# A change to a kernel

A Trainium2 kernel in raw Bass. Each change is traced through the code before it is run; then its result is given, and at the end why.

## The inputs

From the reference program:

~~~python
D_MODEL = 1024
BATCH = 1
SEQ = 256
DEPTH = 1
N_META = 16
S5_WIDTH = D_MODEL // 2
S5_GROUP = 16
S5_GROUPS = S5_WIDTH // S5_GROUP
S5_STATE = 64
DT_MIN = 1e-3
DT_MAX = 1e-1
M_HEADS = 4
M_DK = D_MODEL // 8
M_DV = D_MODEL // 4
M_QK_WIDTH = M_HEADS * M_DK
M_V_WIDTH = M_HEADS * M_DV
M_CHUNK = 64
CONV_WIDTH = 4
D_FF = 4 * D_MODEL
ALPHA = (2.0 * DEPTH) ** 0.25
BETA = (8.0 * DEPTH) ** -0.25
LN_EPS = 1e-5
IN_SIZES = (S5_WIDTH, M_QK_WIDTH, M_QK_WIDTH, M_V_WIDTH, M_V_WIDTH, M_HEADS, M_HEADS, D_MODEL, D_MODEL)
IN_WIDTH = sum(IN_SIZES)
F_GATE_OFFSET = S5_WIDTH + 2 * M_QK_WIDTH + 2 * M_V_WIDTH + M_HEADS
MIX_WIDTH = D_MODEL
HEAD_DIM = 64
ATTN_WIDTH = MIX_WIDTH // 2
N_Q_HEADS = ATTN_WIDTH // HEAD_DIM
N_KV_HEADS = 2
KV_WIDTH = N_KV_HEADS * HEAD_DIM
TOK_WIDTH = MIX_WIDTH - ATTN_WIDTH
N_TOK_HEADS = TOK_WIDTH // HEAD_DIM
N_IN = ATTN_WIDTH + 2 * KV_WIDTH + 2 * TOK_WIDTH
CHUNK = 128
Q_BLOCK = 128
GRID_W = 64
ROPE_THETA = 10000.0
D_FF_2 = 2816
def setup_inputs(seed=0):
    out = dict(first_inputs(seed))
    for name, value in second_inputs(seed + 1).items():
        if name != "x":
            out[name + "_2"] = value
    return out
def setup_inputs(seed=0):
    import zlib
    import numpy as np
    out = dict(_drawn_inputs(seed))
    spreads = {}
    factors = {'qk_conv_b': 8.0,
     's5_lambda_re': 64.0,
     's5_lambda_im': 59.976,
     's5_log_dt': 61.296,
     's5_b_re': 64.0,
     's5_b_im': 64.0,
     's5_c_re': 64.0,
     's5_c_im': 64.0,
     'm_norm_g': 7.538,
     'b_up': 4.402,
     'b_ada_2': 3.815,
     'g_norm1_2': 3.943,
     'g_q_2': 8.0,
     'g_k_2': 8.0,
     'g_tok_v_2': 7.664,
     'b_s_2': 64.0,
     'g_attn_out_2': 5.027,
     'g_tok_out_2': 5.008,
     'g_norm2_2': 3.797,
     'b_conv_2': 8.0}
    for name, (base, spread) in spreads.items():
        noise = np.random.default_rng([zlib.crc32(name.encode()), seed]).standard_normal(out[name].shape)
        drawn = base * np.exp(spread * noise) if base else spread * noise
        out[name] = __import__('jax').numpy.asarray(drawn.astype(out[name].dtype))
    for name, factor in factors.items():
        out[name] = (out[name] * factor).astype(out[name].dtype)
    return out
~~~

## The kernel

This version passes the check below. Parts that the changes do not touch are left out, as marked.

~~~python
from contextlib import ExitStack
import concourse.bass as bass
from concourse import mybir
F32 = mybir.dt.float32
F32R = mybir.dt.float32r
ACT = mybir.ActivationFunctionType
ALU = mybir.AluOpType
AX = mybir.AxisListType
P = 128
D = 1024
KD = D // P
SEQ = 256
META = 16
TOK = SEQ + META
# ... lines 15 to 19 left out
NCK = TOK // STEP
MCK = META // STEP
HEADS, DK, DV = 4, 128, 256
DFF = 4 * D
KF = DFF // P
DFF2 = 2816
KF2 = DFF2 // P
QT = 4
AH = 8
HD = 64
NMOD = 6
# ... lines 31 to 40 left out
B_GS, B_O, B_GM = 20, 28, 36
B_GLU, B_MOUT, B_WO = 44, 52, 60
B_F1 = 68
B_IN2 = B_F1 + 2 * KF
B_OUT2 = B_IN2 + 14
# ... lines 46 to 50 left out
F1_BANKS = ((0, 1), (2, 3))
LOOP1_PAIR = 8
ADA_RING = 4
ADA_SHARE = (1, 1, 1, 1, 2, 2, 0, 0)
# ... lines 55 to 61 stand in the diff
    for name, n in (("lam_re", 16), ("lam_im", 16), ("log_dt", 16), ("power", 64), ("b_in", 44), ("conv_w", 32), ("conv_b", 8), ("s5_d", 16), ("ln0_g", 8), ("ln0_b", 8),
                    ("ln1_g", 8), ("ln1_b", 8), ("b_up", 32), ("ln2_g", 8), ("ln2_b", 8), ("m_norm_g", 8),
                    ("b_ada", 48), ("g_norm1", 8), ("g_q", 1),
                    ("g_k", 1), ("g_tok_v", 1), ("g_attn", 4), ("g_tok", 4), ("g_norm2", 8), ("conv2_w", 132),
                    ("conv2_b", 44), ("g_final", 8), ("c", 8)):
        COLS[name] = (at, n)
        at += n
    return at
NCOL = _layout_cols()
NLAM = 112
NGATE = 32 + HEADS
C_ID, C_ONE, C_BLK, C_ROT, C_SWAP, C_MASK, C_T = 0, 128, 256, 384, 512, 640, 768
C_ONE_ = C_T + NCK
NCONST = C_ONE_ + 1
def ada_rows(slot):
    at = (ADA_LOOP + 1) * KD
# ... lines 78 to 89 left out
class Steps:
    def __init__(self, eng, sem):
        self.eng, self.sem, self.n, self.at = eng, sem, 0, None
    def __call__(self, ins):
        ins.then_inc(self.sem, 1)
        self.n += 1
        self.eng.wait_ge(self.sem, self.n if self.at is None else self.at + self.n)
    def enter(self, i, per):
        self.base, self.per, self.at, self.n = self.n, per, i * per + self.n, 0
    def leave(self, turns):
        assert self.n == self.per, (self.n, self.per)
        self.n, self.at = self.base + turns * self.per, None
def two_blocks(nc: bass.Bass, A: dict, out: bass.AP):
    with ExitStack() as ctx:
        def sb(name, shape, dt=F32, scope=None):
            return (scope or ctx).enter_context(nc.sbuf_tensor(name, shape, dt))
        def sem(name):
            return ctx.enter_context(nc.semaphore(name))
# ... lines 108 to 113 left out
        cols = sb("cols", [P, NCOL])
        cst = sb("cst", [P, NCONST])
        hb = sb("hb", [P, 52])
        mod = sb("mod", [P, NMOD * KD])
        eps = sb("eps", [P, 3])
        sc = sb("silu_c", [P, KD])
        std = sb("std", [P, SEQ])
# ... lines 121 to 194 left out
        ada_acc = sb("ada_acc", [P, 3, D])
# ... lines 196 to 205 left out
        zv = sb("zv", [P, QT, SEQ])
# ... lines 207 to 209 left out
        ws = sb("ws", [P, AH, P])
        wst = sb("wst", [P, AH, P])
# ... lines 212 to 224 left out
        taps = sb("taps", [P, 3, 2, SEQ])
        ca, cb, cg = (taps[:, n] for n in range(3))
# ... lines 227 to 233 stand in the diff
        heads2 = cst[:, C_BLK:C_BLK + P:HD]
        ps = ctx.enter_context(nc.psum_tensor("ps", [P, 8, 512], F32))
# ... lines 236 to 238 left out
        S = {n: sem(n) for n in (
# ... lines 240 to 244 left out
            "u_ev", "qk_ev", "conv_done", "silu_done", "v_ev", "v_turned", "v_copied", "gs_ev", "o_ev", "gm_ev",
            "s5_in", "s5_free", "s5_x", "s5_y", "y_hi", "y_act", "y_lo",
# ... lines 247 to 253 stand in the diff
            "s_done", "max_done", "exp_done", "pt_done", "pt_copied", "o_done", "ao_done", "ao_turned",
            "branch_ms", "branch_std", "branch_hi", "branch_lo", "part_done", "y_sum",
            "ff2_a", "ff2_b", "ff2_ca", "ff2_cb", "ff2_silu", "ff2_g", "ff2_hi", "ff2_lo", "out_ready",
        )}
        NORM = {what: sem(f"r1_{what}") for what in ("sq", "var", "std", "h", "hi", "lo")}
        def norm(what, n=1):
            return NORM[what], n
        LN_BASE = {"var": (0, 1, 3), "std": (0, 1, 3, 5, 7), "rstd": (0, 0, 2, 4, 6), "norm": (0, 3, 4, 5),
                   "norm_act": (0, 0, 3, 6), "turned": (0, 8, 16, 24), "h": (0, 8, 16, 16), "hi": (0, 8, 16, 24), "lo": (0, 8, 16, 16)}
        LN = {what: sem(f"ln_{what}") for what in LN_BASE}
# ... lines 264 to 266 left out
        def col(name, n=0, rows_=P):
            return cols[0:rows_, COLS[name][0] + n:COLS[name][0] + n + 1]
# ... lines 269 to 271 left out
        ident = cst[:, C_ID:C_ID + P]
        ones = cst[:, C_ONE:C_ONE + P]
# ... lines 274 to 291 left out
        def up_bank(j):
            return 4 + (j + 1) % 2 if j else 7
        block = ctx.enter_context(nc.Block())
        @block.sync
        def _(sp):
# ... lines 297 to 299 left out
            sp.dma_start(cst[:, :], A["consts"]).then_inc(S["consts_landed"], 16)
# ... lines 301 to 319 left out
            def ada_in(n, t=0):
                if n >= ADA_RING:
                    sp.wait_ge(S["ada_used"], t + (n - ADA_RING + 1))
                sp.dma_start(ada_w[:, n % ADA_RING], A["w_ada"][t + n]).then_inc(ada_landed[n % ADA_RING], 16)
# ... lines 324 to 368 left out
        def _(pe):
            def evacuated(b):
# ... lines 371 to 373 left out
                for first, n, name in ((B_MOUT, 8, "mout_ev"), (B_GLU, 8, "glu_ev"),
                                       (B_GM, 8, "gm_ev"), (B_O, 8, "o_ev"), (B_GS, 8, "gs_ev"),
                                       (B_Q, 8, "qk_ev"), (B_V, 8, "v_ev"), (B_U, 4, "u_ev")):
                    if c >= first:
                        pe.wait_ge(S[name], c - first + 1)
# ... lines 379 to 595 left out
            def turn_normed(tag, ready):
                for t in range(NT):
                    for half in range(2):
                        pe.wait_ge(*ready[2 * t + half])
                        for m in (4 * half, 4 * half + 2, 4 * half + 1, 4 * half + 3):
                            bank, at = turned_at(tag, m)
# ... lines 602 to 611 left out
            def block(b, bank, name, value, t=0, h=xh, l=xl, first=META):
                if name:
                    pe.wait_ge(S[name], value)
                pe.wait_ge(*lo_made(b, t))
                k = 0
                for n in range(KD):
                    a, z = h[:, n, first:first + SEQ], l[:, n, first:first + SEQ]
                    w_hi, w_lo = (w[:, b % RING, n * P:(n + 1) * P] for w in (wh, wl))
                    for w, x in ((w_hi, a), (w_hi, z), (w_lo, a)):
# ... lines 621 to 634 stand in the diff
                rows_in(b, gh[:, j % 4, :], gl[:, j % 4, :], banks, first)
            first_blocks(B_F1, (up_bank(0), up_bank(1)), lambda n: ln("n1", "lo", n + 1))
# ... lines 637 to 656 stand in the diff
                mm = nc.tensor.matmul(ps[:, 1, 0:SEQ], ones, sq[:, m, :], start=(m == 0), stop=(m == KD - 1))
            mm.then_inc(NORM["var"], 1)
            pe.wait_ge(S["mixing_landed"], 64)
            for n in range(2):
                for q in range(4):
                    mm = nc.tensor.transpose(ps[:, 2 + n, q * P:(q + 1) * P], ws[:, 4 * n + q, :], ident)
                mm.then_inc(S["ws_turned"], 1)
            def turn_y(t):
                pe.wait_ge(*ln("n2", "hi", KD))
                for m in range(KD):
# ... lines 667 to 678 stand in the diff
                for m in range(QT):
                    mm = nc.tensor.transpose(ps[:, 2 + c, m * P:(m + 1) * P], zv[:, m, c * P:(c + 1) * P], ident)
                mm.then_inc(S["zv_turned"], 1)
            def mix_tokens(m):
                pe.wait_ge(S["zv_n"], NT)
                pe.wait_ge(S["y_copied"], 4)
                for c in range(NT):
                    for g in range(2):
                        o = ps[64 * g:64 * g + 64, 6 + m // 2, (m % 2) * SEQ + c * P:(m % 2) * SEQ + (c + 1) * P]
                        mm = nc.tensor.matmul(o, zvt[:, c, m * P + 64 * g:m * P + 64 * g + 64], wst[:, 2 * m + g, :],
# ... lines 689 to 706 left out
            def k_stat():
                pe.wait_ge(S["q_ev"], 1)
                nc.tensor.matmul(ps[:, 2, 0:SEQ], cst[:, C_BLK:C_BLK + P], qs[:, 0, :], start=True, stop=True).then_inc(S["q_stat"], 1)
# ... lines 710 to 744 left out
                        if t == 1:
                            mm.then_inc(S["s_done"], 1)
# ... lines 747 to 754 stand in the diff
                    for t in range(NT):
                        mm = nc.tensor.transpose(ps[:, 4 + h % 2, s * SEQ + t * P:s * SEQ + (t + 1) * P],
                                                 prob[:, h % 2, t, s * P:(s + 1) * P], ident)
                mm.then_inc(S["pt_done"], 1)
            def weigh_v(i):
# ... lines 760 to 767 left out
                for t in range(NT):
                    for n in range(2):
                        at = t * P + 64 * n
# ... lines 771 to 779 left out
            for b in range(B_IN2, B_OUT2):
# ... lines 781 to 792 left out
                elif n >= 2:
                    block(b, b % 2, *free)
                if n in (1, 2):
                    turn_y(n - 1)
# ... lines 797 to 808 stand in the diff
                if n == 10:
                    k_stat()
# ... lines 811 to 865 left out
            def triple(j, i=0):
                up2(j, i)
                rows_down(B_F2 + 3 * j + 1, j - 1, "ff2_lo", i * 4 + j, F2_BANKS, i * 12, first=(j == 1))
# ... lines 869 to 874 left out
            for j in range(KF2 - 4, KF2 - 2):
                triple(j)
# ... lines 877 to 886 stand in the diff
            step = Steps(act, act_step)
            act.dma_start(cols[:, 0:NLAM], A["cols"][:, 0:NLAM]).then_inc(S["lam_landed"], 16)
            act.dma_start(cols[:, NLAM:NCOL], A["cols"][:, NLAM:NCOL]).then_inc(S["cols_landed"], 16)
            def hi(b, t=0):
# ... lines 891 to 895 left out
                nc.scalar.activation(wh[:, b % RING], raw[:, b % RING], ACT.Identity).then_inc(hi_done, 1)
# ... lines 897 to 900 left out
            nc.scalar.activation(lnr[:, :, 0], lnr[:, :, 1], ACT.Sqrt).then_inc(LN["std"], 1)
# ... lines 902 to 904 left out
            for k in range(KD):
                act.wait_ge(LN["turned"], k + 1)
                nc.scalar.activation(res[:, k, :], ps[:, LN0_BANK[k], 0:TOK], ACT.Identity, bias=col("ln0_b", k),
                                     scale=col("ln0_g", k)).then_inc(LN["h"], 1)
            hi(2)
            hi(3)
            def growth():
                act.wait_ge(S["phase_done"], 1)
                nc.scalar.activation(tanh, sigma, ACT.Tanh, scale=0.5).then_inc(S["half_done"], 1)
                act.wait_ge(S["phase_done"], 2)
                nc.scalar.activation(expk, sigk, ACT.Exp).then_inc(S["half_done"], 1)
                nc.scalar.activation(sinh_, turns[:, 0, :], ACT.Sin, scale=HALF_TURN).then_inc(S["half_done"], 1)
                nc.scalar.activation(sink, turns, ACT.Sin, scale=2 * HALF_TURN).then_inc(S["half_done"], 1)
                nc.scalar.activation(cosk, aturns, ACT.Sin, scale=-2 * HALF_TURN, bias=half_pi).then_inc(S["half_done"], 1)
            def plain_c():
                act.wait_ge(S["gates_landed"], 64)
                act.wait_ge(S["c_cleared"], 2)
                for g in range(2):
                    r, hh = slice(64 * g, 64 * g + 64), slice(S5H * g, S5H * (g + 1))
                    nc.scalar.copy(cpr[r, :, 0, hh], s5m[r, 2]).then_inc(S["c_plain"], 1)
                    nc.scalar.copy(cpi[r, :, 0, hh], s5m[r, 3]).then_inc(S["c_plain"], 1)
            def tables():
                act.wait_ge(S["phase_done"], 3)
                nc.scalar.activation(tab[:, 1, :], tab[:, 1, :], ACT.Sin, scale=2 * HALF_TURN).then_inc(S["tables_done"], 1)
# ... lines 929 to 935 left out
            def toeplitz(half, q):
                act.wait_ge(S["c_cleared"], 3)
                taps = ps[32 * q:32 * q + 32, 4, 2 * P * half:2 * P * (half + 1)].rearrange("p (n r) -> p n r", n=2)
                for i in range(STEP):
                    a = 2 * S5H * i
                    nc.scalar.copy(toep[a:a + 2 * S5H, 8 * half + q:8 * half + 8:4, a:P], taps[:, :, 0:P - a]).then_inc(S["toep_done"], 1)
            def y4_copy(c):
                act.wait_ge(S["s5_y"], c + 1)
                nc.scalar.copy(y4[:, 4 * c:4 * c + 4, :], ps[:, 4, 0:SEQ].rearrange("p (s j) -> p s j", s=4)).then_inc(S["y4_ev"], 1)
            def gate_rows():
                act.wait_ge(S["gates_landed"], 64)
                for g in range(2):
# ... lines 948 to 950 left out
                    nc.scalar.copy(rows[:, 2 + g, :], ps[64 + 32 * g:64 + 32 * g + HEADS, 6, 0:TOK]).then_inc(S["gate_ev"], 1)
# ... lines 952 to 955 left out
            def evac(b):
# ... lines 957 to 959 left out
                p_ = ps[:, b % 2, 0:TOK]
# ... lines 961 to 963 left out
                elif b < B_Q:
# ... lines 965 to 967 left out
                    nc.scalar.activation(vr[:, e % 2, :], p_, ACT.Identity, bias=col("b_in", b)).then_inc(S["v_ev"], 1)
                elif b < B_GS:
# ... lines 970 to 972 left out
                    nc.scalar.activation(qkT[:, t, 3:], p_, ACT.Identity, bias=col("b_in", b)).then_inc(S["qk_ev"], 1)
                else:
                    first, dst, name = ((B_GS, tg_s, "gs_ev"), (B_O, tg_o, "o_ev"), (B_GM, tg_m, "gm_ev"))[(b - B_GS) // 8]
                    if first == B_O:
                        act.wait_ge(S["s5_y"], (SEQ * (b - B_O + 1) - 1) // (4 * (STEP + 1) * 2 * S5H) + 1)
                    nc.scalar.activation(dst[:, b - first, :], ps[:, b % 2, 0:SEQ], ACT.Tanh, bias=hb[:, b - B_GS:b - B_GS + 1],
                                         scale=0.5).then_inc(S[name], 1)
# ... lines 980 to 995 left out
            def num_copy(h, t):
                act.wait_ge(S["num_done"], NT * h + t + 1)
                nc.scalar.copy(hraw[:, t, h, :], ps[:, NUM_BANK[h], 0:DV + 1]).then_inc(S["num_copied"], 1)
            for b in range(B_U, B_GLU):
# ... lines 1000 to 1033 left out
                if b == SILU_AT[-1]:
                    nc.scalar.activation(sc[:, :], span("c"), ACT.Silu).then_inc(S["silu_c"], 1)
# ... lines 1036 to 1045 left out
            def gate_heads(m):
# ... lines 1047 to 1049 left out
                nc.scalar.activation(xh[:, m, META:TOK], tg_o[:, m, :], ACT.Identity, scale=col("m_norm_g", m)).then_inc(S["hm_hi"], 1)
                act.wait_ge(S["hm_hi"], m + 1)
                nc.scalar.activation(tg_o[:, m, :], tg_o[:, m, :], ACT.Identity, scale=col("m_norm_g", m)).then_inc(S["hm_f"], 1)
            for b in range(B_GLU, B_MOUT):
# ... lines 1054 to 1060 left out
                nc.scalar.activation(tz[:, j % 2, :], ps[:, b % 2, SEQ:2 * SEQ], ACT.Tanh, scale=0.5).then_inc(S["glu_t"], 1)
            gate_heads(KD - 1)
            def mix_hi(m):
                act.wait_ge(S["mout_ev"], m + 1)
                nc.scalar.activation(mh[:, m, :], tg_s[:, m, :], ACT.Identity).then_inc(S["mix_hi"], 1)
# ... lines 1066 to 1074 left out
            def token_norm(tag, banks, eps_col, b):
                def root(t):
                    act.wait_ge(*ln(tag, "var", t + 1))
                    nc.scalar.activation(tstd[:, t, 0:1], tmv[:, t, 1:2], ACT.Sqrt, bias=eps_col).then_inc(LN["std"], 1)
                def normed(t, half):
                    nc.scalar.activation(xn[:, t, half * 512:(half + 1) * 512], ps[:, banks[t][half], :], ACT.Identity,
                                         bias=tstd[:, t, 1:2], scale=tstd[:, t, 0:1]).then_inc(LN["norm_act"], 1)
# ... lines 1082 to 1091 left out
            def split(tag, dst, g_of, b_of):
                for m in range(KD):
                    bank, at = turned_at(tag, m)
# ... lines 1095 to 1101 left out
            act.dma_start(ws[:, :, :], A["w_s"]).then_inc(S["mixing_landed"], 16)
# ... lines 1103 to 1105 left out
            def relu_block(b, j, t=0, i=0):
                act.wait_ge(blk_done, t + (b + 1))
                if j >= 2:
                    act.wait_ge(S["f_lo"], i * 8 + (j - 1))
                bias = cols[:, bass.ds(i * 8 + (COLS["b_up"][0] + j), 1)]
                nc.scalar.activation(relu[:, j % 2, :], ps[:, up_bank(j), 0:SEQ], ACT.Relu, bias=bias).then_inc(S["f_relu"], 1)
                act.wait_ge(S["f_relu"], i * 8 + (j + 1))
                nc.scalar.activation(gh[:, j % 4, :], relu[:, j % 2, :], ACT.Square).then_inc(S["f_hi"], 1)
            hi(B_F1 + AHEAD)
            relu_block(B_F1, 0)
            def pair(j, i=0):
                b, t = B_F1 - 2 + 2 * j, i * 16
                hi(b + AHEAD, t)
                relu_block(b, j, t, i)
                hi(b + 1 + AHEAD, t)
            relu_block(B_F1 + 1, 1)
# ... lines 1122 to 1131 stand in the diff
                act.wait_ge(*ln("n2", "turned", turns_needed(m)))
                if m >= 2:
                    act.wait_ge(*norm("h", m - 1))
                nc.scalar.activation(sq[:, m, :], ps[:, bank, at:at + SEQ], ACT.Square, bias=col("ln2_b", m),
                                     scale=col("ln2_g", m)).then_inc(NORM["sq"], 1)
            def n2_out(m):
                bank, at = turned_at("n2", m)
                act.wait_ge(*norm("h", KD if m < 4 else m + 1))
                nc.scalar.activation(y[:, m, :], ps[:, bank, at:at + SEQ], ACT.Identity, bias=col("ln2_b", m),
                                     scale=col("ln2_g", m)).then_inc(LN["hi"], 1)
            act.wait_ge(*norm("var"))
            nc.scalar.activation(std[:, :], ps[:, 1, 0:SEQ], ACT.Sqrt, bias=eps[:, 2:3]).then_inc(NORM["std"], 1)
# ... lines 1144 to 1151 left out
            for n in range(2):
                act.wait_ge(S["ws_turned"], n + 1)
                nc.scalar.copy(wst[:, 4 * n:4 * n + 4, :].rearrange("p h q -> p (h q)"), ps[:, 2 + n, :]).then_inc(S["ws_copied"], 1)
# ... lines 1155 to 1165 left out
            def probt_copy(h):
# ... lines 1167 to 1169 left out
                nc.scalar.copy(probt[:, h % 2, :, :].rearrange("p s t -> p (s t)"), ps[:, 4 + h % 2, :]).then_inc(S["pt_copied"], 1)
            def zv_copy(c):
# ... lines 1172 to 1174 left out
                nc.scalar.copy(zvt[:, c, :], ps[:, 2 + c, :]).then_inc(S["zv_copied"], 1)
            def q_std(first):
                act.wait_ge(S["q_stat"], first + 3)
# ... lines 1178 to 1191 left out
            def row_bias(t):
                step(nc.scalar.activation(ss_bias[:, t:t + 1], ss[:, 2 * t:2 * t + 1], ACT.Identity, bias=eps[:, 2:3], scale=1.0 / D))
            def row_root(t):
                nc.scalar.activation(row_rstd[:, t:t + 1], ss[:, 2 * t + 1:2 * t + 2], ACT.Sqrt, bias=ss_bias[:, t:t + 1], scale=1.0 / D)\
                    .then_inc(LN["std"], 1)
            ROTATED = (2, 3)
            sums = [0]
            for b in range(B_IN2, B_OUT2):
                n = b - B_IN2
# ... lines 1201 to 1210 stand in the diff
                        .then_inc(S["zv_std"], 1)
                if n == 11:
# ... lines 1213 to 1217 left out
                if n == 12:
                    for m in range(QT):
                        nc.scalar.activation(mh[:, QT + m, :], zu[:, m, :], ACT.Identity, scale=col("g_tok", m)).then_inc(S["branch_hi"], 1)
# ... lines 1221 to 1229 left out
                p_ = ps[:, b % 2, 0:SEQ]
                if n < 2 * QT:
                    nc.scalar.activation((zv if n < QT else zu)[:, n % QT, :], p_, ACT.Gelu_apprx_tanh).then_inc(S["z_act"], 1)
                elif n == 2 * QT:
                    nc.scalar.copy(vv[:, :], p_).then_inc(S["v2_ev"], 1)
# ... lines 1235 to 1273 left out
            nc.scalar.activation(xn[:, 1, 512:1024], y_tm[:, 1, 512:1024], ACT.Identity, scale=row_rstd[:, 1:2]).then_inc(LN["norm_act"], 1)
            split("r2", tg_m, lambda m: gain[:, 1, m:m + 1], lambda m: mod[:, M_SH2 + m:M_SH2 + m + 1])
            act.wait_ge(S["mixed"], QT)
            act.dma_start(g_row, A["g_final"][None, :].to_broadcast([P, D])).then_inc(S["mixing_landed"], 16)
            def centre_taps(j, i, which, b=None):
                dst, bank, off = ((ca, 0, 0), (cb, 1, KF2))[which]
# ... lines 1280 to 1289 left out
            def high2(j, i):
                act.wait_ge(S["ff2_g"], i * 4 + (j + 1))
                nc.scalar.activation(gh[:, j % 4, :], cg[:, j % 2, :], ACT.Identity).then_inc(S["ff2_hi"], 1)
# ... lines 1293 to 1319 left out
            for half in range(2):
                act.wait_ge(S["row_mm"], half + 3)
                nc.scalar.activation(gate2[:, half * 512:(half + 1) * 512], ps[:, 6 + half, :], ACT.Identity, scale=float(D))\
                    .then_inc(S["row_ev"], 1)
# ... lines 1324 to 1329 left out
        def _(dve):
# ... lines 1331 to 1354 left out
            dve.wait_ge(LN["std"], 1)
# ... lines 1356 to 1360 left out
            def split(tag, src, first):
# ... lines 1362 to 1365 left out
                for m in range(KD):
                    dve.wait_ge(*ln(tag, "h", m + 1))
                    V.tensor_copy(xh[:, m, first:TOK], src[:, m, :]).then_inc(LN["hi"], 1)
# ... lines 1369 to 1510 left out
            def scan_out(c):
                r = rad[:, 4 * c:4 * c + 4, :].rearrange("p s j -> p (s j)")
                V.tensor_tensor_scan(zz[:, 0, :], r, sA[:, 0, :], 0.0, ALU.mult, ALU.add).then_inc(dve_step, 1)
                V.tensor_tensor_scan(zz[:, 1, :], r, sB[:, 0, :], 0.0, ALU.mult, ALU.add).then_inc(dve_step, 1)
# ... lines 1515 to 1561 left out
            for b in range(B_U, B_GLU):
# ... lines 1563 to 1590 left out
                if b == 41:
                    V.tensor_scalar(scaled_id[:, 0, :], ident, 4 * ALPHA, None, ALU.mult).then_inc(S["identities"], 1)
                    V.tensor_scalar(scaled_id[:, 1, :], ident, ALPHA, None, ALU.mult).then_inc(S["identities"], 1)
# ... lines 1594 to 1604 left out
            V.tensor_scalar(hsm[:, 1], hsm[:, 1], LN_EPS, None, ALU.add).then_inc(S["hvar"], 1)
# ... lines 1606 to 1626 left out
            for b in range(B_MOUT, B_WO):
# ... lines 1628 to 1633 left out
                V.tensor_tensor(tg_s[:, m, :], tg_s[:, m, :], tw[:, m % 2, :], ALU.add).then_inc(S["mout_ev"], 1)
# ... lines 1635 to 1637 left out
            def token_norm(tag, banks, quarter, block_end, b):
# ... lines 1639 to 1642 left out
                def rstd(t):
                    dve.wait_ge(*ln(tag, "std", t + 1))
# ... lines 1645 to 1664 left out
            def ada(n, acc_, t=0):
                k, acc = n % KD, ada_acc[:, acc_, :]
                dve.wait_ge(ada_landed[n % ADA_RING], t * (16 // ADA_RING) + 16 * (n // ADA_RING + 1))
                if k:
                    dve.wait_ge(S["ada_used"], t + n)
                w = ada_w[:, n % ADA_RING]
                if k == 0:
                    ins = V.tensor_scalar(acc, w, sc[:, 0:1], None, ALU.mult)
                else:
# ... lines 1674 to 1682 stand in the diff
                lo(B_F1 - 1 + 2 * j + AHEAD)
# ... lines 1684 to 1689 stand in the diff
                    b = B_F1 - 1 + 2 * (LOOP1_PAIR + q)
                    lo(b + AHEAD, i * 16)
                    lo(b + 1 + AHEAD, i * 16)
                    for _ in range(ADA_SHARE[q]):
# ... lines 1694 to 1701 stand in the diff
            token_norm("n2", F1_BANKS, 3, B_IN2, B_IN2 - 1 + AHEAD)
            for m in range(KD):
                bank, at = turned_at("n2", m)
                dve.wait_ge(*norm("sq", m + 1))
                V.tensor_scalar(tg_m[:, m, :], ps[:, bank, at:at + SEQ], gain[:, 2, m:m + 1], gain[:, 3, m:m + 1], ALU.mult, ALU.add)\
                    .then_inc(NORM["h"], 1)
            dve.wait_ge(*norm("std"))
            step(V.reciprocal(spread, std[:, :]))
            def r1_low(m):
                dve.wait_ge(*norm("hi", m + 1))
                V.scalar_tensor_tensor(xl[:, m, META:TOK], tg_m[:, m, :], mod[:, M_SH1 + m:M_SH1 + m + 1], xh[:, m, META:TOK].bitcast(F32),
                                       ALU.add, ALU.subtract).then_inc(NORM["lo"], 1)
# ... lines 1714 to 1739 left out
            def q_scales(first):
                dve.wait_ge(S["q_std"], first // 2 + 2)
# ... lines 1742 to 1761 left out
            def gated_part(q, t, bank, branch, dh):
                V.scalar_tensor_tensor(pieces[q % 2], ps[:, bank, :], branch_rstd[:, NT * branch + t:NT * branch + t + 1],
                                       gate1[:, dh * 512:(dh + 1) * 512], ALU.mult, ALU.mult).then_inc(S["part_done"], 1)
# ... lines 1765 to 1773 left out
            for n in range(B_OUT2 - B_IN2):
                if n == 10:
                    dve.wait_ge(S["b3_full"], reads[0] + 1)
                    bank3_read(V.tensor_copy(vtok[:, :, :].rearrange("p s e -> p (s e)"), ps[:, 3, 0:SEQ]))
                    for m in range(QT):
# ... lines 1779 to 1785 left out
                        V.tensor_tensor(zu[:, m, :], zu[:, m, :], zv[:, m, :], ALU.mult).then_inc(S["tok_done"], 1)
# ... lines 1787 to 1801 left out
                lo(B_IN2 + n + AHEAD)
                for r in ada_rows(n):
                    ada(r, 1)
                if n == 3:
# ... lines 1806 to 1815 stand in the diff
                    V.tensor_reduce(zms[:, c, :], sq[:, 2 * c:2 * c + 2, :].rearrange("p a (h e) -> p (a h) e", e=HD), AX.X, ALU.add)\
                        .then_inc(S["zv_ms"], 1)
                if n == 8:
                    dve.wait_ge(S["zv_std"], 1)
                    step(V.reciprocal(zms[:, :, :], zms[:, :, :]))
                    for c in range(NT):
# ... lines 1822 to 1830 stand in the diff
                if n in (2, 4):
                    dve.wait_ge(blk_done, b)
# ... lines 1833 to 1856 left out
            def row_reciprocal(tag, t):
                dve.wait_ge(*ln(tag, "std", t + 1))
# ... lines 1859 to 1881 left out
            def outer_taps(j, i, which):
                dst, bank, off = ((ca, 0, 0), (cb, 1, KF2))[which]
                done = S["ff2_cb" if which else "ff2_ca"]
# ... lines 1885 to 1887 left out
                V.scalar_tensor_tensor(dst[:, j % 2, 0:SEQ - 1], ps[:, bank, 1:SEQ], w2, dst[:, j % 2, 0:SEQ - 1], ALU.mult, ALU.add)\
                    .then_inc(done, 1)
# ... lines 1890 to 1900 left out
            for j in range(1, LOOP2_TRIPLE):
                triple(j)
# ... lines 1903 to 1911 stand in the diff
                    triple(LOOP2_TRIPLE + q, i)
            step.leave((KF2 - LOOP2_TRIPLE) // 4 - 1)
# ... lines 1914 to 1918 left out
            dve.wait_ge(S["row_ev"], 4)
            dve.wait_ge(S["mixing_landed"], 80)
            for t in range(NT):
                for half in range(2):
# ... lines 1923 to 1930 left out
                    V.tensor_tensor(z, z, f, ALU.add).then_inc(S["y_sum"], 1)
# ... lines 1932 to 1939 left out
        def _(pool):
# ... lines 1941 to 1963 left out
            def square_low(j, i=0):
                pool.wait_ge(S["f_relu"], i * 8 + (j + 1))
                G.tensor_tensor(relu2[:, j % 2, :], relu[:, j % 2, :], relu[:, j % 2, :], ALU.mult).then_inc(pool_step, 1)
                pool.wait_ge(pool_step, i * 8 + (j + 2))
                pool.wait_ge(S["f_hi"], i * 8 + (j + 1))
                G.tensor_tensor(gl[:, j % 4, :], relu2[:, j % 2, :], gh[:, j % 4, :].bitcast(F32), ALU.subtract).then_inc(S["f_lo"], 1)
# ... lines 1970 to 1991 left out
def _cols(v):
    return v.reshape(-1, P).T
def kernel(**inputs):
# ... lines 1995 to 1997 left out
    I = {k: np.asarray(v) for k, v in inputs.items()}
# ... lines 1999 to 2027 left out
    def states(v):
        return v.reshape((NS5, P) + v.shape[2:]).swapaxes(0, 1)
    twice = lambda v: np.concatenate([v, v])[:, None]
    vectors = {
        "b_in": _cols(b_main),
        "conv_w": np.concatenate([_cols(I["qk_conv_w"][0, n]) for n in range(4)], 1),
        "conv_b": _cols(I["qk_conv_b"][0]), "s5_d": np.concatenate([I["s5_d"][0].reshape(NS5, 2 * S5H).T, np.zeros((P - 2 * S5H, NS5), f)]),
        "ln0_g": _cols(I["ln0_g"]), "ln0_b": _cols(I["ln0_b"]),
        "ln1_g": _cols(I["ln1_g"][0]), "ln1_b": _cols(I["ln1_b"][0]), "b_up": _cols(I["b_up"][0]),
# ... lines 2037 to 2043 stand in the diff
        "conv2_b": _cols(I["b_conv_2"][0]), "g_final": _cols(I["g_final_2"]), "c": _cols(I["c_2"][0]),
    }
    vectors["power"] = np.tile(np.repeat(np.arange(1, STEP + 1), NS5).astype(f), (P, 1))
    cols = np.concatenate([vectors[n] for n in COLS], 1)
    s5_mats = np.stack([states(I["s5_b_re"][0]), states(I["s5_b_im"][0]),
                        states(I["s5_c_re"][0].transpose(0, 2, 1)), states(I["s5_c_im"][0].transpose(0, 2, 1))], 1)
    consts = np.zeros((P, NCONST), f)
    consts[:, C_ID:C_ID + P] = np.eye(P)
    consts[:, C_ONE:C_ONE + P] = 1.0 / D
# ... lines 2053 to 2070 left out
    arrays = {
        "x": I["x"], "meta_tokens": I["meta_tokens"], "w_stream": stream, "cols": cols, "consts": consts,
        "s5_mats": s5_mats, "sel": sel, "rope": rope,
# ... lines 2074 to 2080 stand in the diff
    }
    arrays = {k: np.ascontiguousarray(v) for k, v in arrays.items()}
    nc = bacc.Bacc("TRN2", target_bir_lowering=False, num_devices=1)
    A = {k: nc.dram_tensor(f"in_{k}", v.shape, mybir.dt.from_np(v.dtype), kind="ExternalInput").ap() for k, v in arrays.items()}
    out = nc.dram_tensor("out_0", (1, SEQ, D), F32, kind="ExternalOutput").ap()
# ... lines 2086 to 2088 left out
~~~

## The check

Each version is built for the chip and then run in the instruction-level simulator with its race detector on. The run must end, and the outputs must be finite and agree with the reference within bounds. A version can fail by a data race, a semaphore race, a deadlock, NaN or inf, wrong values, a read of memory that it has not written, or a refusal by the build. The simulator fills memory that was never written with NaN and refuses most reads of bytes that still belong to an earlier tile.

## Change 1, to the kernel above

~~~diff
--- before.py
+++ after.py
@@ -55,7 +55,8 @@
 ADA_LOOP = 3
 SP_LOOP = B_F1 + 20
 LOOP2_TRIPLE = 10
-M_SH1, M_SC1, M_GT1, M_SH2, M_SC2, M_GT2 = (n * KD for n in range(NMOD))
+M_GT1, M_SH1, M_SC1, M_SH2, M_SC2, M_GT2 = (n * KD for n in range(NMOD))
+MOD_ORDER = (2, 0, 1, 3, 4, 5)
 COLS = {}
 def _layout_cols():
     at = 0
@@ -227,7 +228,7 @@
         flat = lambda t: t.rearrange("p a b -> p (a b)")
         y_tm = flat(res[:, :, :])[:, 0:NT * D].rearrange("p (t d) -> p t d", t=NT)
         gate1 = taps[:, 0:2].rearrange("p a b t -> p (a b t)")
-        gate2, g_row, diag = flat(zv[:, :, :]), flat(wst[:, :, :]), flat(ws[:, :, :])
+        gate2, g_row = flat(zv[:, :, :]), flat(wst[:, :, :])
         pieces = [flat(b[:, :, :])[:, 0:512] for b in (qs, qg)]
         branch_rstd, ss, ss_bias, row_rstd = hb[:, 0:4], hb[:, 4:8], hb[:, 8:10], hb[:, 10:14]
         q_scale = hb[:, 16:32].rearrange("p (i t h) -> p i t h", i=QT, t=NT)
@@ -247,7 +248,7 @@
             "cs_done", "e_done", "p_done", "num_done", "num_copied", "hvar", "hstd", "hnorm",
             "h_turned", "h_gated", "hm_f", "hm_hi", "hm_lo",
             "glu_t", "glu_ev", "mout_ev", "mix_hi", "mix_lo", "quarter_summed", "identities",
-            "ada_used", "mod_mm", "mod_done", "silu_c", "f_relu", "f_hi", "f_lo",
+            "ada_used", "mod_mm", "mod_row", "mod_turned", "mod_done", "silu_c", "f_relu", "f_hi", "f_lo",
             "mixing_landed", "ws_turned", "ws_copied", "y_turned", "y_copied", "row_diag", "row_mm", "row_ev",
             "z_act", "zv_turned", "zv_copied", "zv_ms", "zv_std", "zv_n", "mixed", "tok_pre", "tok_done", "tok_sq",
             "q_ev", "q_stat", "q_std", "b3_full", "b3_free", "v2_ev", "qk_ready",
@@ -621,14 +622,22 @@
                         mm = nc.tensor.matmul(ps[:, bank, 0:SEQ], w, x, start=(k == 0), stop=(k == 3 * KD - 1))
                         k += 1
                 mm.then_inc(blk_done, 1)
-            def modulation(acc, used, done, at=0, bank=7):
+            def modulation_row(acc, used, bank=7):
                 pe.wait_ge(S["ada_used"], used)
-                if done is not None:
-                    pe.wait_ge(S["mod_done"], done)
-                for m in range(KD):
-                    mm = nc.tensor.matmul(ps[:, bank, at + m:at + m + 1], ada_acc[:, acc, m * P:(m + 1) * P],
-                                          cst[:, C_ONE_:C_ONE_ + 1], start=True, stop=True)
+                for q in range(4):
+                    mm = nc.tensor.matmul(ps[32 * q:32 * q + 32, bank, 0:SEQ], ones[:, 0:32], ada_acc[:, acc, q * SEQ:(q + 1) * SEQ],
+                                          start=True, stop=True)
                 mm.then_inc(S["mod_mm"], 1)
+            def turn_modulation(nth, bank=7):
+                pe.wait_ge(S["mod_row"], nth)
+                for half in range(2):
+                    mm = nc.tensor.transpose(ps[:, bank, SEQ + half * P:SEQ + (half + 1) * P], std[:, half * P:(half + 1) * P], ident)
+                mm.then_inc(S["mod_turned"], 1)
+            def gate_row(acc, need):
+                pe.wait_ge(S["row_diag"], need)
+                for half in range(2):
+                    nc.tensor.matmul(ps[:, 6 + half, :], ones, ada_acc[:, acc, half * 512:(half + 1) * 512], start=True, stop=True)\
+                        .then_inc(S["row_mm"], 1)
             def rows_down(b, j, name, value, banks, t=0, first=False):
                 pe.wait_ge(*lo_made(b, t))
                 pe.wait_ge(S[name], value)
@@ -637,20 +646,21 @@
             def pair(j, i=0):
                 block(B_F1 - 2 + 2 * j, up_bank(j), "f_relu", i * 8 + (j - 1), i * 16)
                 rows_down(B_F1 - 1 + 2 * j, j - 2, "f_lo", i * 8 + (j - 1), F1_BANKS, i * 16, first=(j == 2))
-            for j in range(2, LOOP1_PAIR - 1):
+            for j in range(2, LOOP1_PAIR):
                 pair(j)
             with pe.Fori(0, 3) as i:
                 for q in range(8):
-                    pair(LOOP1_PAIR - 1 + q, i)
+                    pair(LOOP1_PAIR + q, i)
+                    if q == 6:
+                        modulation_row(0, i * 8 + 16)
                     if q == 7:
-                        modulation(0, i * 8 + 16, None)
-            block(B_IN2 - 4, up_bank(KF - 1), "f_relu", KF - 2)
-            rows_down(B_IN2 - 3, KF - 3, "f_lo", KF - 2, F1_BANKS)
-            modulation(1, KD, None, bank=6)
+                        turn_modulation(i + 1)
             for t in range(NT):
                 add_residual(t, 1, F1_BANKS)
+            pe.wait_ge(S["mod_done"], ADA_LOOP)
+            gate_row(1, KD)
             last_rows(B_IN2 - 2, [(gh[:, j % 4, :], gl[:, j % 4, :]) for j in (KF - 2, KF - 1)], F1_BANKS, lambda k: (S["f_lo"], KF - 1 + k))
-            pe.wait_ge(S["mod_done"], ADA_LOOP + 1)
+            pe.wait_ge(S["row_ev"], 2)
             turn_normed("n2", (ln("n2", "norm_act"), ln("n2", "norm_act", 2), ln("n2", "norm"), ln("n2", "norm_act", 3)))
             for m in range(KD):
                 pe.wait_ge(*norm("sq", m + 1))
@@ -667,12 +677,6 @@
                     mm = nc.tensor.transpose(ps[:, 4 + 2 * t + m // 4, (m % 4) * P:(m % 4 + 1) * P],
                                              res[:, m, META + t * P:META + (t + 1) * P], ident)
                 mm.then_inc(S["y_turned"], 1)
-            def gate_row():
-                pe.wait_ge(S["row_diag"], KD)
-                pe.wait_ge(S["y_copied"], 2)
-                for half in range(2):
-                    nc.tensor.matmul(ps[:, 4 + half, :], ones, diag[:, half * 512:(half + 1) * 512], start=True, stop=True)\
-                        .then_inc(S["row_mm"], 1)
             def turn_zv(c):
                 pe.wait_ge(S["z_act"], QT)
                 pe.wait_ge(S["ws_copied"], c + 1)
@@ -747,8 +751,7 @@
             def turn_probs(h):
                 pe.wait_ge(S["exp_done"], h + 1)
                 if h == 0:
-                    pe.wait_ge(S["mod_done"], NMOD - 1)
-                    pe.wait_ge(S["row_ev"], 2)
+                    pe.wait_ge(S["mod_done"], ADA_LOOP + 1)
                 if h >= 2:
                     pe.wait_ge(S["pt_copied"], h - 1)
                 for s in range(NT):
@@ -797,12 +800,11 @@
                 if n == 4:
                     turn_zv(0)
                     turn_zv(1)
-                if n == 5:
-                    gate_row()
                 if n == 8:
-                    pe.wait_ge(S["row_ev"], 2)
-                    modulation(1, (NMOD - 1) * KD, None, 0, 5)
+                    pe.wait_ge(S["y_copied"], 4)
+                    modulation_row(1, (NMOD - 1) * KD, 5)
                 if n == 9:
+                    turn_modulation(ADA_LOOP + 1, 5)
                     turn_v2()
                     for m in range(QT):
                         mix_tokens(m)
@@ -877,10 +879,7 @@
             up2(KF2 - 2)
             up2(KF2 - 1, 0, NBLK - 5)
             rows_down(NBLK - 3, KF2 - 3, "ff2_lo", KF2 - 2, F2_BANKS)
-            pe.wait_ge(S["row_diag"], 2 * KD)
-            for half in range(2):
-                nc.tensor.matmul(ps[:, 6 + half, :], ones, ada_acc[:, 2, half * 512:(half + 1) * 512], start=True, stop=True)\
-                    .then_inc(S["row_mm"], 1)
+            gate_row(2, 2 * KD)
             last_rows(NBLK - 2, [(gh[:, j % 4, :], gl[:, j % 4, :]) for j in (KF2 - 2, KF2 - 1)], F2_BANKS, lambda k: (S["ff2_lo"], KF2 - 1 + k))
         @block.scalar
         def _(act):
@@ -1122,10 +1121,19 @@
             hi(B_F1 + 1 + AHEAD)
             for j in range(2, LOOP1_PAIR):
                 pair(j)
+            def modulation_copy(nth, bank=7):
+                act.wait_ge(S["mod_mm"], nth)
+                nc.scalar.activation(std[:, :], ps[:, bank, 0:SEQ], ACT.Identity, scale=float(D)).then_inc(S["mod_row"], 1)
             with act.Fori(0, 3) as i:
                 for q in range(8):
                     pair(LOOP1_PAIR + q, i)
+                    if q == 6:
+                        modulation_copy(i + 1)
             hi(B_IN2 - 2 + AHEAD)
+            for half in range(2):
+                act.wait_ge(S["row_mm"], half + 1)
+                nc.scalar.activation(gate1[:, half * 512:(half + 1) * 512], ps[:, 6 + half, :], ACT.Identity, scale=float(D))\
+                    .then_inc(S["row_ev"], 1)
             token_norm("n2", F1_BANKS, eps[:, 1:2], B_IN2 - 1 + AHEAD)
             for m in range(KD):
                 bank, at = turned_at("n2", m)
@@ -1201,10 +1209,8 @@
                 hi(b + AHEAD)
                 if n in (5, 6):
                     zv_copy(n - 5)
-                if n == 7:
-                    for half in range(2):
-                        act.wait_ge(S["row_mm"], half + 1)
-                        nc.scalar.copy(gate1[:, half * 512:(half + 1) * 512], ps[:, 4 + half, :]).then_inc(S["row_ev"], 1)
+                if n == 9:
+                    modulation_copy(ADA_LOOP + 1, 5)
                 if n == 8:
                     act.wait_ge(S["zv_ms"], NT)
                     nc.scalar.activation(zms[:, :, :], zms[:, :, :], ACT.Sqrt, bias=eps[:, 2:3], scale=1.0 / HD)\
@@ -1674,9 +1680,15 @@
                     ins = V.scalar_tensor_tensor(acc, w, sc[:, k:k + 1], acc, ALU.mult, ALU.add)
                 ins.then_inc(S["ada_used"], 1)
             def mod_out(p_, nth, i=0, bank=7):
-                dve.wait_ge(S["mod_mm"], i + nth)
-                V.tensor_tensor(mod[:, bass.ds(i * KD + p_ * KD, KD)], ps[:, bank, 0:KD],
-                                cols[:, bass.ds(i * KD + (COLS["b_ada"][0] + p_ * KD), KD)], ALU.add).then_inc(S["mod_done"], 1)
+                dve.wait_ge(S["mod_turned"], i + nth)
+                V.tensor_tensor(mod[:, bass.ds(i * KD + p_ * KD, KD)].rearrange("p (q h) -> p q h", h=2),
+                                ps[:, bank, SEQ:2 * SEQ].rearrange("p (h q r) -> p q h r", h=2, q=4)[:, :, :, 0],
+                                cols[:, bass.ds(i * KD + (COLS["b_ada"][0] + p_ * KD), KD)].rearrange("p (q h) -> p q h", h=2), ALU.add)\
+                    .then_inc(S["mod_done"], 1)
+            def row_biases(acc, first):
+                for m in range(KD):
+                    V.scalar_tensor_tensor(ada_acc[:, acc, m * P:(m + 1) * P], ident, col("b_ada", first + m),
+                                           ada_acc[:, acc, m * P:(m + 1) * P], ALU.mult, ALU.add).then_inc(S["row_diag"], 1)
             lo(B_F1 + AHEAD)
             dve.wait_ge(S["silu_c"], 1)
             for j in range(1, LOOP1_PAIR):
@@ -1684,6 +1696,8 @@
                 lo(B_F1 + 2 * j + AHEAD)
                 ada(j - 1, 1)
             ada(KD - 1, 1)
+            dve.wait_ge(S["ada_used"], KD)
+            row_biases(1, M_GT1)
             with dve.Fori(0, ADA_LOOP) as i:
                 n = KD
                 for q in range(8):
@@ -1694,8 +1708,7 @@
                         ada(n, 0, i * 8)
                         n += 1
                 mod_out(1, 1, i)
-            mod_out(0, ADA_LOOP + 1, bank=6)
-            dve.wait_ge(S["mod_done"], ADA_LOOP + 1)
+            dve.wait_ge(S["mod_done"], ADA_LOOP)
             step(V.scalar_tensor_tensor(gain[:, 0, :], mod[:, M_SC1:M_SC1 + KD], 1.0, span("g_norm1"), ALU.add, ALU.mult))
             step(V.tensor_tensor(gain[:, 2, :], gain[:, 0, :], span("ln2_g"), ALU.mult))
             step(V.tensor_tensor(gain[:, 3, :], gain[:, 0, :], span("ln2_b"), ALU.mult))
@@ -1806,10 +1819,6 @@
                     dve.wait_ge(S["y_turned"], NT)
                     for q in range(4):
                         V.tensor_copy(y_tm[:, q // 2, (q % 2) * 512:(q % 2 + 1) * 512], ps[:, 4 + q, :]).then_inc(S["y_copied"], 1)
-                    dve.wait_ge(S["ws_turned"], 2)
-                    for m in range(KD):
-                        V.tensor_scalar(diag[:, m * P:(m + 1) * P], ident, mod[:, M_GT1 + m:M_GT1 + m + 1], float(D), ALU.mult, ALU.mult)\
-                            .then_inc(S["row_diag"], 1)
                 if n in (6, 7):
                     c = n - 6
                     dve.wait_ge(S["zv_copied"], 2 * c + 1)
@@ -1822,9 +1831,9 @@
                         dve.wait_ge(S["zv_copied"], 2 * c + 2)
                         z = zvt[:, c, :].rearrange("p (h e) -> p h e", e=HD)
                         V.tensor_tensor(z, z, zms[:, c, :, None].to_broadcast([P, AH, HD]), ALU.mult).then_inc(S["zv_n"], 1)
-                if n == 9:
-                    mod_out(NMOD - 2, NMOD - 1, bank=5)
-                    dve.wait_ge(S["mod_done"], NMOD - 1)
+                if n == 10:
+                    mod_out(NMOD - 2, ADA_LOOP + 1, bank=5)
+                    dve.wait_ge(S["mod_done"], ADA_LOOP + 1)
                     step(V.scalar_tensor_tensor(gain[:, 1, :], mod[:, M_SC2:M_SC2 + KD], 1.0, span("g_norm2"), ALU.add, ALU.mult))
             for b in range(B_OUT2, B_F2):
                 n = b - B_OUT2
@@ -1903,9 +1912,7 @@
                 if j >= 2:
                     ada((NMOD - 1) * KD + j - 2, 2)
             dve.wait_ge(S["ada_used"], NMOD * KD)
-            for m in range(KD):
-                V.scalar_tensor_tensor(ada_acc[:, 2, m * P:(m + 1) * P], ident, col("b_ada", (NMOD - 1) * KD + m),
-                                       ada_acc[:, 2, m * P:(m + 1) * P], ALU.mult, ALU.add).then_inc(S["row_diag"], 1)
+            row_biases(2, M_GT2)
             with dve.Fori(0, (KF2 - LOOP2_TRIPLE) // 4 - 1) as i:
                 step.enter(i, 8)
                 for q in range(4):
@@ -2037,7 +2044,7 @@
         "ln2_g": _cols(I["ln2_g"][0]), "ln2_b": _cols(I["ln2_b"][0]), "m_norm_g": _cols(I["m_norm_g"][0]),
         "lam_re": states(I["s5_lambda_re"][0]), "lam_im": states(I["s5_lambda_im"][0]),
         "log_dt": states(np.repeat(I["s5_log_dt"][0][:, None], S5P, 1)),
-        "b_ada": _cols(I["b_ada_2"][0]), "g_norm1": _cols(I["g_norm1_2"][0]),
+        "b_ada": _cols(I["b_ada_2"][0].reshape(NMOD, D)[list(MOD_ORDER)].reshape(-1)), "g_norm1": _cols(I["g_norm1_2"][0]),
         "g_q": twice(I["g_q_2"][0]), "g_k": twice(I["g_k_2"][0]), "g_tok_v": twice(I["g_tok_v_2"][0]),
         "g_attn": _cols(I["g_attn_out_2"][0]), "g_tok": _cols(I["g_tok_out_2"][0]), "g_norm2": _cols(I["g_norm2_2"][0]),
         "conv2_w": np.concatenate([_cols(I["w_conv_2"][0, n]) for n in range(3)], 1),
@@ -2074,7 +2081,7 @@
         "w_gates": np.concatenate([w_in[:, gates_at:gates_at + 4], np.zeros((D, NGATE - 2 * HEADS), f), w_in[:, gates_at + 4:gates_at + 8]], 1)
         .reshape(KD, P, NGATE).transpose(1, 0, 2),
         "b_gates": b_in[gates_at:gates_at + 8].reshape(2, HEADS).T,
-        "w_ada": I["w_ada_2"][0].reshape(KD, P, NMOD, D).transpose(2, 0, 1, 3).reshape(NMOD * KD, P, D),
+        "w_ada": I["w_ada_2"][0].reshape(KD, P, NMOD, D).transpose(2, 0, 1, 3)[list(MOD_ORDER)].reshape(NMOD * KD, P, D),
         "w_s": I["w_s_2"][0].transpose(1, 0, 2),
         "b_s": I["b_s_2"][0],
         "g_final": I["g_final_2"].reshape(-1),
~~~

### Trace

1. The diff, in order.
 - Constants: `M_GT1` becomes 0, `M_SH1` 8, `M_SC1` 16; `MOD_ORDER = (2, 0, 1, 3, 4, 5)`.
 - `diag` (on `ws`) goes; semaphores `mod_row`, `mod_turned` come.
 - PE: `modulation` is replaced by `modulation_row` (four 32-row matmuls into columns 0:256), `turn_modulation` (two transposes of `std` into columns 256:512) and `gate_row(acc, need)` into banks 6, 7.
 - PE loop 1: the static loop takes pairs 2..7, the loop 8 + q for three turns; tail pair 31 goes; `gate_row(1, KD)` comes before `last_rows`.
 - PE second part: `turn_probs` waits on `mod_done` 4; `gate_row` at n == 5 goes; n == 8 runs `modulation_row` on bank 5, n == 9 `turn_modulation`.
 - ACT: `modulation_copy` into `std`; gate1 evacuation moves before `token_norm("n2")`.
 - DVE: `mod_out` reads transposed columns; `row_biases(1, M_GT1)`; the diag loop goes; `mod_out` moves to n == 10.
 - Host: `b_ada` and `w_ada` are permuted.

2. Order of the modulation parts. Reference order is sh1, sc1, gt1, sh2, sc2, gt2 by the old constants. `[list(MOD_ORDER)]` gives gt1, sh1, sc1, sh2, sc2, gt2, matching the new constants. `w_ada` is indexed by part after `transpose(2, 0, 1, 3)`, so the permutation is on the right axis. Part 0 goes to `ada_acc[:, 1]`, parts 1..3 to acc 0 in the loop, part 4 to acc 1, part 5 to acc 2. Consistent.

3. The PE loop count. Before: static 2..6, loop 7..30, tail 31 up. Now static 2..7, loop 8..31. `KF` = 32, so `pair(31)` does `block(B_F1+60)` and `rows_down(B_F1+61, 29)`. The old tail did `block(B_IN2 - 4)`, where `B_IN2` = 68+64 = 132, giving 128 = B_F1+60, and `rows_down(129, KF-3 = 29)`. Same. In pair(8+q, i), `f_relu` is waited at i*8 + 7 + q; ACT's `relu_block` for up-block 8+q waits with the same base. Semaphore offsets i*16 for blocks agree. The `first=(j == 2)` case stays in the static part. `gh` slot (j-2)%4 and bank parity are invariant under 8.

4. Bank 7 sharing. `up_bank(j)` for j ≥ 1 is 4 or 5, and 7 only for j = 0. `F1_BANKS` are 0..3. Bank 7 is used at up-block 0, read by ACT long before; bank 6 is free there. `modulation_row(0, i*8+16)` needs ada_used 16 at i = 0: `ada(0..6, 1)`, `ada(KD-1, 1)` make 8, and the loop adds 8 per turn by `ADA_SHARE` sum 1+1+1+1+2+2 = 8, all by q = 5. No hang: at q = 6 on PE, DVE has only needed the `lo` work of earlier q.

5. Does `modulation_row` write legal tiles? Output `ps[32q:32q+32, 7, 0:256]`, stationary `ones[:, 0:32]` K = 128, M = 32: column tiles at 0, 32, 64, 96, as the Trainium skill's TensorE page permits. `start=True` clears only its bank and quadrant. ACT then reads all 128 partitions, 256 columns. The four matmuls finish in program order by the TensorE page, so the increment on the last covers all. `ada_acc` is summed over partitions with 1/D, and ACT scales by D: row q on partitions 32q..32q+31 holds d in q*256..q*256+255.

6. Is the transposition right? `std[:, half*128:...]` transposed: out[r, p] = std[p, half*128 + r], with p = 32q + any. Column SEQ + half*128 + 32q gives d = 256q + 128half + r, i.e. block m = 2q + half. `mod_out` views columns 256:512 as (h q r) with h = 2, q = 4, r = 32, after "p h q r", and the rearranged target "p q h r" at r = 0 yields [p, q, h]. `mod[...]` as (q h) with h = 2 has m = 2q + h. Correct. The PE transposes write float32; `std` is fp32, `ident` fp32.

7. Who else uses `std` during loop 1? The printed uses are the `norm` Sqrt after `n2`, with DVE `V.reciprocal(spread, std)`. Over the three loop turns: `modulation_copy(i+1)` overwrites `std` while PE's transposes of turn i-1 must be done. ACT waits `mod_mm` i+1, incremented by PE's modulation_row after the earlier `turn_modulation` in PE order; TensorE completes in order, so the read is ordered. PE's `modulation_row` of turn i+1 rewrites bank 7 columns 0:256, read by ACT's copy; PE waited `mod_row` i in `turn_modulation`. But DVE's `mod_out` reads bank 7 columns 256:512 in turn i, while PE goes on. What holds PE's next `modulation_row` behind it? It waits `ada_used` (i+1)*8+16, which DVE raises only after `mod_out(…, i)` in its own queue; a DVE `ada` of turn i+1 starts after it, and the `ada(0-step)` increments come at completion in FIFO order. For the last turn, i = 2, `gate_row` waits `mod_done` 3. Closed.

8. Overwrite of `ada_acc[:, 0]` in the next turn: DVE `ada(k == 0)` of turn i+1 overwrites acc 0, which PE's matmul of turn i read. DVE's `mod_out` waits `mod_turned` i+1, after `mod_mm`. Ordered.

9. `row_biases(1, M_GT1)`. It adds ident*bias to each 128 block: column sums gain b. It waits `ada_used` ≥ 8 first, so the RAW on acc 1 is covered. `first = 0`, `col("b_ada", m)` is gt1's bias; for acc 2, `M_GT2` = 40 equals `(NMOD-1)*KD`. In-place elementwise fp32, legal. `row_diag` reaches 8, then 16: `gate_row(2, 16)`. `cols` arrived earlier; `b_in` uses the same tensor, though DVE's own wait on `cols_landed` is in left-out lines. DVE's `mod_out` read the same span before.

10. `ada_acc[:, 1]` reuse: PE's `gate_row(1)` reads it; part 4 overwrites it by `ada(r, 1)` in the IN2 loop. What orders DVE behind the read? `token_norm("n2")` on DVE waits on ACT statistics and PE's `last_rows`, issued after `gate_row`; matmuls complete in order, so `blk_done` of it covers the read. Transitively closed.

11. `gate1` = `taps[:, 0:2]`, written by ACT early, in place of n == 7. Who else uses `taps` between? `ca, cb, cg` serve the ff2 part, after `gated_part` reads `gate1`. Earlier uses of the buffer region before loop 1, if `taps` shares memory with something, are in left-out lines; it is declared by `sb("taps", …)` with the default scope. `gated_part` reads it after `row_ev`≥2, formerly by `turn_probs`. Now PE waits `row_ev` 2 before `turn_normed`, so everything downstream is behind it. `row_ev` 4 and `row_mm` 3, 4 stay.

12. Banks 6, 7 for `gate_row` against others: `turn_normed("n2")` may write banks up to 7; PE waits `row_ev` 2 first, ACT's reads done. `gate_row` starts after `mod_done` 3, so DVE's read of bank 7 is done. ACT reading 6 and 7 while PE's `last_rows` is in 0..3: no shared bank. Does ACT deadlock? ACT waits `row_mm`, then `token_norm`, while PE's `last_rows` needs `f_lo` 31, 32 from Pool, and `lo_made` for blocks 130, 131; the `hi(B_IN2-2+AHEAD)` precedes, the `hi(B_IN2-1+AHEAD)` sits in `token_norm`. `gate_row` needs only `mod_done` and `row_diag`, both earlier. PE's `add_residual` precedes it. No cycle.

13. Bank 5 at n = 8. `y_copied` ≥ 4 guards banks 4..7 read by DVE at y copy. `mix_tokens` writes 6, 7. `turn_probs(0)` writes bank 4, `turn_probs(1)` bank 5; h = 0 waits `mod_done` 4. At n == 8 PE waits `ada_used` 40; previously the same wait at the same n. At n == 9 PE waits `mod_row` 4 from ACT's n == 9, which comes before its `p_` work for block 9 but after block 8's evacuation. PE at n == 9: `turn_modulation` placed after block 9 in order, or before; ACT at n == 9 needs `mod_mm` 4 (PE n == 8) and `hi(b+AHEAD)`, whose ring wait is on earlier blocks. ACT's evacuation of block 8 needs PE's block 8 and stands behind ACT's `zv_ms` wait, which DVE's n == 6 and 7 meet. DVE's `mod_out` at n == 10 needs `mod_turned` 4 from PE n == 9. PE block 10 needs `lo` produced before or at earlier n because of AHEAD. PE's `mix_tokens` waits `zv_n` from DVE n == 8. No cycle.

14. `std` at n == 9: its last read was `spread` reciprocal by DVE, before n = 0, with `step` waits; PE's r1 `xh` chain and `ada` counts follow it, and ACT waits `mod_mm` 4, behind `ada_used` 40 made by DVE later. But `q_std(first)` on ACT may use `std`: lines left out. `q_stat` value 3 and above comes after `k_stat` at n == 10, later than n == 9, and PE's `turn_modulation` reads `std` at n == 9 before `k_stat`. Covered by PE order.

15. `mod_done` 4 at DVE before `gain[:, 1]`, and `M_SH2` bias read by ACT's `split("r2")`: `mod_done` 3 long past. DVE `r1_low` reads `M_SH1` after `mod_done` 3. ACT's r1 hi bias depends on DVE's `NORM` chain. `mod[:, 0:8]` (gt1) is now never written; no printed reader of `M_GT1` in `mod` remains, since `diag` is gone. `gain[:, 0]` reads part 2, made at i = 1? `mod_out(1, 1, i)` writes p_ + i = 1, 2, 3: sh1, sc1, sh2. Good.

16. Removing the `ws_turned` wait with `diag` leaves `ws` unwritten afterwards; the `wst` alias `g_row` is untouched. The riskiest new access is DVE's bank 7 read beside the next turn's rewrite; `pe.wait_ge(S["ada_used"], used)` closes it. The forecast is a pass, with residual doubt in left-out lines.

Verdict before the run: it passes the check (chance of passing: 77 in 100).

### Result

The version passed the check. It also gave the right result on a Trainium2 chip.

## Why change 1 passed

A near version deadlocked:

~~~text
DeadlockException: Deadlock detected!
simulate(): machine quiescent with 23 timeline(s) still parked — deadlock:
  Core 0: PE waits for DVE, DVE waits for ACT, ACT waits for PE.
  The program has branches, so an instruction said to be still to come may never run.
  Core 0: PE is stuck at I-3310 (Matmult, kernel.py:628): ada_used (Sem176) is 14 and must be >= 16. DVE I-8157 (TensorScalarPtr, kernel.py:1680) adds 1 on each pass of its loop, and DVE is stuck in that loop at I-8220; 23 more instructions would add to it.
[cut]
~~~

From that version to this one:

~~~diff
--- before.py
+++ after.py
@@ -647,19 +647,17 @@
                 block(B_F1 - 2 + 2 * j, up_bank(j), "f_relu", i * 8 + (j - 1), i * 16)
                 rows_down(B_F1 - 1 + 2 * j, j - 2, "f_lo", i * 8 + (j - 1), F1_BANKS, i * 16, first=(j == 2))
-            for j in range(2, LOOP1_PAIR - 1):
+            for j in range(2, LOOP1_PAIR):
                 pair(j)
             with pe.Fori(0, 3) as i:
                 for q in range(8):
-                    pair(LOOP1_PAIR - 1 + q, i)
-                    if q == 5:
+                    pair(LOOP1_PAIR + q, i)
+                    if q == 6:
                         modulation_row(0, i * 8 + 16)
-                    if q == 6:
+                    if q == 7:
                         turn_modulation(i + 1)
-            block(B_IN2 - 4, up_bank(KF - 1), "f_relu", KF - 2)
-            rows_down(B_IN2 - 3, KF - 3, "f_lo", KF - 2, F1_BANKS)
+            for t in range(NT):
+                add_residual(t, 1, F1_BANKS)
             pe.wait_ge(S["mod_done"], ADA_LOOP)
             gate_row(1, KD)
-            for t in range(NT):
-                add_residual(t, 1, F1_BANKS)
             last_rows(B_IN2 - 2, [(gh[:, j % 4, :], gl[:, j % 4, :]) for j in (KF - 2, KF - 1)], F1_BANKS, lambda k: (S["f_lo"], KF - 1 + k))
             pe.wait_ge(S["row_ev"], 2)
@@ -1130,5 +1128,5 @@
                 for q in range(8):
                     pair(LOOP1_PAIR + q, i)
-                    if q == 5:
+                    if q == 6:
                         modulation_copy(i + 1)
             hi(B_IN2 - 2 + AHEAD)
~~~

The fragile place is the meeting of three queues inside loop 1. `modulation_row(0, i * 8 + 16)` on PE needs DVE's eighth `ada` of the turn, and `ADA_SHARE = (1, 1, 1, 1, 2, 2, 0, 0)` puts the last two at q = 5, after `lo(b + AHEAD, i * 16)` and `lo(b + 1 + AHEAD, i * 16)` with b = B_F1 + 25. The second needs block B_F1+26+AHEAD split, and ACT issues that `hi` first in `pair(14)`, its q = 6.

In the near version PE asked at q = 5, after its `pair(12)` because its loop ran `LOOP1_PAIR - 1 + q`. ACT's `relu_block` of pair 13 waits on `blk_done` of block B_F1+24, which PE issues only in the next pair. So ACT could not pass that wait; had it passed, `modulation_copy` at q = 5 would park it before `pair(14)`. The message fits: `ada_used` is 14 (8 + 1+1+1+1+2), needs 16, DVE stuck in the loop, and "PE waits for DVE, DVE waits for ACT, ACT waits for PE".

Now PE runs `pair(LOOP1_PAIR + q, i)` and both sides meet at `q == 6`, after `pair(14)`. ACT's needed `hi` and PE's block are behind them, so DVE reaches 16. The rule comes from the code; the message confirms the cycle. The waits inside `hi` and `lo` are not printed.

The trace in hindsight. The deciding step was 4, but it closes the meeting only partly: it counts 8 `ada` per turn "all by q = 5", which is right, and says DVE "has only needed the lo work of earlier q" without following that `lo` to ACT. The last of it, block B_F1+26+AHEAD, comes from ACT's `pair(14)`, at q = 6, so the margin is exact. Step 3's recount of pair 31 holds. Two small slips leave the verdict as it is. Before `modulation_row` of turn i+1 PE has waited for `mod_row` i+1, not the i of step 7. And `row_biases(1, M_GT1)` runs before the loop that holds the first `mod_out`, so the last sentence of step 9 gives it no support. Steps 9, 10, 12 and 14 lean on left-out lines: `cols_landed`, `last_rows`, the banks of `turn_normed`, and which increments bring `q_stat` to 3. The simulator pass and the right result on a chip settle those doubts for this version; the simulator pass alone would not settle the chip.

To carry over. When a wait is put into a software-pipelined loop shared by several engines, write down which pair each engine has reached at that q, and follow every producer of the awaited count through its own waits, including the run-ahead splits, before calling it free of a cycle.
